# A change to a kernel

A Trainium2 kernel in Tile for eight cores. Each change is traced through the code before it is run; then its result is given, and at the end why.

## The inputs

From the reference program:

~~~python
D_MODEL = 1024
BATCH = 1
SEQ = 1024
DEPTH = 1
GRID_W = 64
CTX_LEN = 256
D_MIX = D_MODEL
D_SSM = D_MIX // 2
SSM_HEADDIM = 64
SSM_HEADS = D_SSM // SSM_HEADDIM
SSM_STATE = 128
SSM_GROUPS = 2
SSM_CONV = 5
SSD_CHUNK = 128
XBC_DIM = D_SSM + 2 * SSM_GROUPS * SSM_STATE
D_CONV = D_MIX - D_SSM
CONV_WIDTH = 31
IN_COLS = D_SSM + XBC_DIM + 2 * SSM_HEADS + 2 * D_CONV
PEER_HEADS = 8
PEER_KEY_DIM = 256
N_KEYS = 128
N_EXPERTS = N_KEYS * N_KEYS
PEER_TOPK = 16
PEER_BLOCK = 128
EPS = 1e-6
kernel_name = "hymba_ssd_conformer_peer_dit_layer"
_first_inputs = setup_float32
~~~

The reference program's inputs, by name, type and shape, before any split over the cores:

~~~text
x: bfloat16 [1, 1024, 1024]
c: bfloat16 [1, 1024]
ctx: bfloat16 [1, 256, 1024]
c_ctx: bfloat16 [1024]
ada_w: bfloat16 [1, 1024, 6144]
ada_b: bfloat16 [1, 6144]
norm1_w: bfloat16 [1, 1024]
norm2_w: bfloat16 [1, 1024]
w_in: bfloat16 [1, 1024, 2576]
ssm_conv_w: bfloat16 [1, 5, 1024]
ssm_conv_b: bfloat16 [1, 1024]
ssm_dt_bias: bfloat16 [1, 2, 8]
ssm_a_log: bfloat16 [1, 2, 8]
ssm_d: bfloat16 [1, 8]
ssm_norm_w: bfloat16 [1, 512]
cfm_conv_w: bfloat16 [1, 31, 512]
cfm_conv_b: bfloat16 [1, 512]
cfm_ln_w: bfloat16 [1, 512]
cfm_ln_b: bfloat16 [1, 512]
w_out: bfloat16 [1, 1024, 1024]
peer_wq: bfloat16 [1, 1024, 2048]
peer_subkeys: bfloat16 [1, 8, 2, 128, 128]
peer_u: bfloat16 [1, 16384, 1024]
peer_v: bfloat16 [1, 16384, 1024]
final_norm_w: bfloat16 [1024]
~~~

## The kernel

This version passes the check below. Parts that the changes do not touch are left out, as marked.

~~~python
import numpy as np
import ml_dtypes
import concourse.bass as bass
import concourse.tile as tile
from concourse import mybir
BF = mybir.dt.bfloat16
F32 = mybir.dt.float32
I32 = mybir.dt.int32
AF = mybir.ActivationFunctionType
OP = mybir.AluOpType
AX = mybir.AxisListType
RG = [list(range(8))]
CAND = [16 // (a + 1) for a in range(8)]
NC = 50
def input_shard_spec():
    ax = ("core_a", "core_b", "hbm")
    return {
        "ada_w": (None, None, ax),
        "ada_b": (None, ax),
        "peer_u": (None, ax, None),
        "peer_v": (None, ax, None),
    }
def _tables():
    i = np.arange(128)
    b = np.zeros((128, 4, 128), np.float32)
# ... lines 26 to 47 left out
def kernel(tc, ins, outs):
    nc = tc.nc
    V, S, G, PE, SP = nc.vector, nc.scalar, nc.gpsimd, nc.tensor, nc.sync
    UNQ = nc.scalar
# ... lines 52 to 59 left out
    with es:
        C = es.enter_context(tc.sbuf_pool(name="const", bufs=1))
        PS = es.enter_context(tc.psum_pool(name="ps", bufs=1))
        P = es.enter_context(tc.sbuf_pool(name="persist", bufs=1))
        def bank(shape, dtype=F32, name="bank", tag="b"):
            return PS.tile(shape, dtype, name=name, tag=tag, bufs=4 if tag == "b" else 2)
        def mm(o, l, r, start, stop):
            PE.matmul(o, l, r, start=start, stop=stop)
        segs, cur = {}, [None, 0]
        def seg(name):
            ins_ = nc.cur_bb.bb.instructions
            if cur[0] is not None:
                segs.setdefault(cur[0], []).extend(ins_[cur[1]:])
            cur[0], cur[1] = name, len(ins_)
        def order(eng, *names, ready=False):
            et = eng.engine
            skip = () if ready else tc._collective_ready_signals
            ls = [[i for i in segs[n] if i.engine == et and i.name not in skip] for n in names]
            ls = [x for x in ls if x]
            for a, b in zip(ls, ls[1:]):
                for i in b:
                    for k in a:
                        tc.add_manual_dep(i, k.name, mybir.DependencyInfo(mybir.DependencyClass.NoSync, mybir.DependencyReason.DATA),
                                          reason="order")
        uid = [0]
        def rsqrt(s0, s1, r, eps):
            uid[0] += 1
            u = uid[0]
            v, y, t = (W.tile([128, 1], F32, name=f"r{c}{u}", tag=f"r{c}1") for c in "vyt")
            V.tensor_scalar(v[r], s0, s1, eps, OP.add, OP.add)
            V.tensor_scalar(y[r].bitcast(I32), v[r].bitcast(I32), -0.5, float(0x5F3759DF), OP.mult, OP.add)
            for _ in range(2):
                V.tensor_tensor(t[r], y[r], y[r], OP.mult)
                V.scalar_tensor_tensor(t[r], t[r], -0.5, v[r], OP.mult, OP.mult)
                V.scalar_tensor_tensor(y[r], t[r], 1.5, y[r], OP.add, OP.mult)
            return y
        cb = C.tile([128, 4, 128], BF, name="cb")
        ci = C.tile([128, 180], I32, name="ci")
        cc = C.tile([128, 16], F32, name="cc")
        ident, iota_b, mskF, mskB = cb[:, 0, :], cb[:, 1, :], cb[:, 2, :], cb[:, 3, :]
        xt = P.tile([128, 1024], BF, name="xt")
        skT = P.tile([128, 16, 128], BF, name="skT")
        xo = P.tile([128, 1024], F32, name="xo")
        g2b = P.tile([128, 1024], BF, name="g2b")
        fwb = P.tile([128, 1024], BF, name="fwb")
        h2T = P.tile([128, 8, 128], BF, name="h2T")
        uvb = P.tile([128, 16384], BF, name="uvb")
        big = P.tile([128, 24576], BF, name="big")
        t16 = P.tile([128, 8192], BF, name="t16")
# ... lines 109 to 119 left out
        M = mx.enter_context(tc.sbuf_pool(name="mixer", bufs=1))
        W = mx.enter_context(tc.sbuf_pool(name="work", bufs=2))
        xw = M.tile([128, 2, 512], BF, name="xw")
        xd = M.tile([128, 2, 512], BF, name="xd")
        ST = M.tile([128, 2, 8, 128], BF, name="ST")
        sc0 = M.tile([128, 128], BF, name="sc0")
        sN = M.tile([128, 128], BF, name="sN")
        sA = M.tile([128, 128], BF, name="sA")
        sB = M.tile([128, 128], BF, name="sB")
        sC = M.tile([17, 256], BF, name="sC")
        sH = M.tile([31, 256], BF, name="sH")
        sD = M.tile([16, 128], BF, name="sD")
        V.memset(sD[:], 0.0)
        xh = W.tile([4, 1024], BF, name="xh", tag="xn", bufs=2)
        rowb = xo[:].bitcast(BF)[0:1, 0:1728]
        srow = M.tile([1, 40], BF, name="srow")
        w_out = M.tile([128, 8, 1024], BF, name="w_out")
# ... lines 137 to 166 left out
        smT = C.tile([128, 50], F32, name="smT")
        ctT = C.tile([128, 22], F32, name="ctT")
        pt = bank([128, 1024], BF)
        PE.transpose(pt[:, 0:22], sc0[0:22, :], cb[0:22, 0, 0:22])
        V.tensor_copy(ctT[:], pt[:, 0:22])
        th = W.tile([128, 16], F32, name="th_c")
        sc2 = C.tile([128, 2, 8], BF, name="sc2")
# ... lines 174 to 180 left out
        hp.__enter__()
        modm = C.tile([128, 6, 2], F32, name="modm")
        moda = C.tile([128, 8, 12], F32, name="moda")
        V.scalar_tensor_tensor(modm[:], pa[:, 0:12].rearrange("p (i c) -> p i c", c=2), 0.5,
                               ctT[:, 16:22].unsqueeze(2).to_broadcast([128, 6, 2]), OP.mult, OP.add)
        hp.__exit__(None, None, None)
        V.tensor_copy(w_x[0:1, 2:6:2, 0], modm[0:1, 0])
        SP.dma_start(w_x[:, 2:4], wv[:, 2:4, 512:1552])
        SP.dma_start(w_x[:, 4:8], wv[:, 4:8, 512:1552])
        def prs(o, ss, eps, V=V):
            p, n = o.shape
            v = W.tile([128, 2], F32, name="pv_", bufs=3)
            V.tensor_scalar(v[0:p, 0:n], ss, eps, None, OP.add)
            quake(o, v[0:p, 0:n], V)
        def quake(o, v, V=V):
            p, n = o.shape
            t = W.tile([128, 2], F32, name="pt_", bufs=3)[0:p, 0:n]
            V.tensor_scalar(o.bitcast(I32), v.bitcast(I32), -0.5, float(0x5F3759DF), OP.mult, OP.add)
            for _ in range(2):
                V.tensor_tensor(t, o, o, OP.mult)
                if V is G:
                    V.tensor_tensor(t, t, v, OP.mult)
                    V.tensor_scalar(t, t, -0.5, 1.5, OP.mult, OP.add)
                    V.tensor_tensor(o, t, o, OP.mult)
                    continue
                V.scalar_tensor_tensor(t, t, -0.5, v, OP.mult, OP.mult)
                V.scalar_tensor_tensor(o, t, 1.5, o, OP.add, OP.mult)
        ssx = C.tile([128, 8], F32, name="ssx")
        rsx = C.tile([128, 8], F32, name="rsx")
        xn = W.tile([128, 1024], BF, name="xn", tag="xn", bufs=2)
        junk = W.tile([128, 1024], BF, name="junk", bufs=1)
        S.activation(junk[:], xt[:], AF.Square, accum_out=ssx[:, 0:1])
        prs(rsx[:, 0:1], ssx[:, 0:1], 1024e-6)
        V.tensor_scalar(xn[:], xt[:], rsx[:, 0:1], 32.0, OP.mult, OP.mult)
        pxs = [bank([128, 4, 128], BF, name="px") for _ in range(2)]
        for k in range(8):
            PE.transpose(pxs[k // 4][:, k % 4, :], xn[:, k * 128:(k + 1) * 128], ident)
        junk = W.tile([128, 1024], BF, name="junk", bufs=1)
        S.activation(junk[0:4], xh[:], AF.Square, accum_out=ssx[0:4, 1:2])
        prs(rsx[0:4, 1:2], ssx[0:4, 1:2], 1024e-6)
        xnh = W.tile([4, 1024], BF, name="xnh", tag="xn", bufs=2)
        V.tensor_scalar(xnh[:], xh[:], rsx[0:4, 1:2], 32.0, OP.mult, OP.mult)
        ph = bank([128, 8, 4], BF, name="ph")
        for k in range(8):
            PE.transpose(ph[:, k, :], xnh[:, k * 128:(k + 1) * 128], cb[0:4, 0, 0:4])
        for q in range(2):
            junk = W.tile([128, 1024], BF, name="junk", bufs=1)
            S.activation(junk[:], ctx[q], AF.Square, accum_out=ssx[:, 2 + q:3 + q])
        prs(rsx[:, 2:4], ssx[:, 2:4], 1024e-6, G)
        with tc.collective(replica_groups=RG, shared_outs=[moda[:]], sems=1) as c1:
            n1 = c1.remote_dma_broadcast_einops(moda[:], modm[:].rearrange("p i c -> p (i c)"),
                                                remote_sem=c1.sems[0], repeat="R p f -> S p R f")
            c1.wait_inc(c1.sems[0], n1, acquire=[moda[:]])
        mod = moda[:].rearrange("p r (i c) -> p (r i) c", c=2)
        pt = bank([128, 1024], BF)
        PE.transpose(pt[:, 0:8], sN[0:8, :], cb[0:8, 0, 0:8])
        n1T = C.tile([128, 8], F32, name="n1T")
        V.tensor_copy(n1T[:], pt[:, 0:8])
        cvT = C.tile([128, 112], F32, name="cvT")
        pt = bank([128, 1024], BF, tag="v")
        PE.transpose(pt[:, 0:40], sB[0:40, :], cb[0:40, 0, 0:40])
        V.tensor_scalar(cvT[:, 0:40], pt[:, 0:40], 0.5, None, OP.mult)
        for j in range(8):
            for k in range(5):
                w1 = cvT[:, k * 8 + j:k * 8 + j + 1]
                if k % 3 == 1:
                    S.activation(dgx[:, j, k], ident, AF.Copy, scale=w1)
                else:
                    V.tensor_scalar(dgx[:, j, k], ident, w1, None, OP.mult)
        pt = bank([128, 1024], BF, tag="u")
        for j in range(2):
            PE.transpose(pt[:, j * 32:j * 32 + 31], sH[:, j * 128:(j + 1) * 128], cb[0:31, 0, 0:31])
        V.tensor_scalar(cvT[:, 40:102].rearrange("p (j k) -> p j k", j=2), pt[:, 0:64].rearrange("p (j k) -> p j k", j=2)[:, :, 0:31], 0.5, None, OP.mult)
        pt = bank([128, 1024], BF, tag="u")
        PE.transpose(pt[:, 0:10], sD[0:10, :], cb[0:10, 0, 0:10])
        V.tensor_scalar(cvT[:, 102:112], pt[:, 0:10], 0.5, None, OP.mult)
        dgc = M.tile([128, 2, 5, 128], BF, name="dgc")
        vvT = C.tile([128, 34], F32, name="vvT")
        pt = bank([128, 1024], BF, tag="u")
        for j in range(2):
            PE.transpose(pt[:, j * 32:j * 32 + 17], sC[:, j * 128:(j + 1) * 128], cb[0:17, 0, 0:17])
        V.tensor_scalar(vvT[:].rearrange("p (j k) -> p j k", j=2), pt[:, 0:64].rearrange("p (j k) -> p j k", j=2)[:, :, 0:17], 0.5, None, OP.mult)
        hlf2 = C.tile([1, 128], BF, name="hlf2")
        one1 = C.tile([35, 128], BF, name="one1")
        hlf1 = C.tile([1, 128], BF, name="hlf1")
        V.memset(hlf1[:], 0.5)
        V.memset(one1[:], 1.0)
        cf = C.tile([128, 5, 128], F32, name="cf")
        triF, triB, sGT, sLT, ones32 = (cf[:, q, :] for q in range(5))
        neg = C.tile([128, 2, 128], BF, name="neg")
# ... lines 271 to 277 left out
        zp = M.tile([128, 2, 18, 64], BF, name="uva")
        V.memset(zp[:, :, 0], 0.0)
        V.memset(zp[:, :, 17], 0.0)
        uph = M.tile([128, 2, 2, 94], BF, name="uph")
        V.memset(uph[:], 0.0)
        xcT = M.tile([128, 2, 260], BF, name="xcT")
# ... lines 284 to 287 left out
        abc = C.tile([128, 16], F32, name="abc")
        dbc = C.tile([128, 8], F32, name="dbc")
# ... lines 290 to 292 left out
        ws1 = C.tile([128, 2, 8], F32, name="ws1")
# ... lines 294 to 303 left out
        uns = [W.tile([128, 1024], BF, name="un", bufs=3) for _ in range(3)]
        for un in uns:
# ... lines 306 to 316 left out
        SP.dma_start(ci[:], d_i[:])
        def diags(dst, src, lo, hi, n):
            for o in range(lo, hi, n):
                m = min(n, hi - o)
                G.tensor_tensor(dst[:, o:o + m], ident.unsqueeze(1).to_broadcast([128, m, 128]),
                                src[:, o:o + m].unsqueeze(2).to_broadcast([128, m, 128]), OP.mult)
# ... lines 323 to 329 left out
        hT = M.tile([128, 8, 132], BF, name="hT")
        seg('hT')
        for k in range(8):
            if k < 4:
                V.tensor_scalar(hT[:, k, 2:130], pxs[0][:, k], ws1[:, 0, k:k + 1], mod[:, k, 0:1], OP.mult, OP.add)
            else:
                S.activation(hT[:, k, 2:130], pxs[1][:, k - 4], AF.Identity, bias=mod[:, k, 0:1], scale=ws1[:, 0, k:k + 1])
        hh = W.tile([128, 8, 4], F32, name="hh", bufs=1)
# ... lines 338 to 346 left out
        for q in range(2):
# ... lines 348 to 350 left out
            xc = W.tile([128, 1024], BF, name="xc", tag="xn", bufs=2)
# ... lines 352 to 354 left out
            for k in range(8):
                PE.transpose(pc[:, k, :], xc[:, k * 128:(k + 1) * 128], ident)
            seg(None)
            pcx.append(pc)
# ... lines 359 to 362 left out
        g1b = M.tile([128, 1024], BF, name="g1b")
        modf = C.tile([128, 16], BF, name="modf")
        V.tensor_copy(modf[:, 0:8], mod[:, 16:24, 0])
        V.tensor_copy(modf[:, 8:16], mod[:, 40:48, 0])
        seg("g1b")
        for w, dst in ((0, g1b),):
            for q in range(2):
                p = bank([128, 512], name="pgb2", tag="u")
# ... lines 371 to 377 left out
        def softplus(o, ps, n):
            ab_ = W.tile([128, 32], F32, name="spa")
            u = W.tile([128, 32], F32, name="spu")
            y = W.tile([128, 32], F32, name="spy")
            e = W.tile([128, 32], F32, name="spe")
            f = W.tile([128, 32], F32, name="spf")
# ... lines 384 to 400 left out
        xbT = M.tile([128, 8, 132], BF, name="xbT")
        for j0 in (0, 3, 6):
# ... lines 403 to 411 left out
            o = xbT[:, j0:j0 + n, :].rearrange("p a b -> p (a b)")
            (S.copy if j0 == 3 else V.tensor_copy)(o, pb[:, 0:n * 132])
            if j0 == 0:
                dt = C.tile([128, 16], F32, name="dt")
                ac = C.tile([128, 16], F32, name="ac")
# ... lines 417 to 422 left out
                acum = C.tile([128, 32], F32, name="acum")
                nac = C.tile([128, 16], F32, name="nac")
                V.tensor_copy(acum[:], pk[:, 0:32])
                V.tensor_scalar(nac[:], acum[:, 0:16], -1.0, None, OP.mult)
                stm = M.tile([128, 8, 132], BF, name="stm")
                ets = C.tile([128, 16], F32, name="ets")
                eac = C.tile([128, 16], F32, name="eac")
                wst = C.tile([128, 16], F32, name="wst")
                t3 = W.tile([128, 16], F32, name="t3", bufs=1)
# ... lines 432 to 436 left out
        def silu2(o, ps, n, tag="th512"):
            t = W.tile([128, 384 if tag == "thc" else 512], F32, name="ths", tag=tag, bufs=1 if tag == "thc" else 2)
            S.activation(t[:, 0:n], ps, AF.Tanh)
            V.scalar_tensor_tensor(o, t[:, 0:n], 1.0, ps, OP.add, OP.mult)
        def conv_t(src, j0, nj, t0, o):
            p = bank([128, 512], name="pcv")
            mm(p[:, 0:nj * 128], hlf1[:], rowb[:, j0 * 128:(j0 + nj) * 128], True, False)
            for j in range(nj):
                for k in range(5):
                    mm(p[:, j * 128:(j + 1) * 128], src[:, j0 + j, t0 + k:t0 + k + 128], dgx[:, j0 + j, k], False, j == nj - 1 and k == 4)
            silu2(o, p[:, 0:nj * 128], nj * 128)
        xs = M.tile([128, 512], BF, name="xs")
        Bn = M.tile([128, 256], BF, name="Bn")
        BCT = M.tile([128, 4, 128], BF, name="BCT")
        conv_t(xbT, 4, 2, 0, Bn[:])
        conv_t(xbT, 0, 4, 0, xs[:])
        def hb(ap):
            return ap.unsqueeze(2).to_broadcast([128, 8, 64])
        v3 = lambda ap: ap.rearrange("p (h c) -> p h c", c=64)
        V.tensor_copy(stm[:, :, 128:132].bitcast(F32), ets[:].rearrange("p (d h) -> p h d", d=2))
        for d in range(2):
            V.tensor_tensor(v3(xw[:, d]), v3(xs[:]), hb(wst[:, d * 8:d * 8 + 8]), OP.mult)
            p = bank([128, 512], name="pst")
            for g in range(2):
                mm(p[:, g * 256:(g + 1) * 256], Bn[:, g * 128:(g + 1) * 128], xw[:, d, g * 256:(g + 1) * 256], True, True)
            (V.tensor_copy if d == 1 else S.copy)(stm[:, :, d * 64:(d + 1) * 64], p[:].rearrange("p (h c) -> p h c", c=64))
        hp.__exit__(None, None, None)
        wo = ins["w_out"][0].rearrange("(k p) c -> p k c", p=128)
        seg("wol")
        V.tensor_copy(w_out[0:1, 0:8:4, 0], stm[0:1, 0, 0:2])
        SP.dma_start(w_out[:, 0:4], wo[:, 0:4])
        SP.dma_start(w_out[:, 4:8], wo[:, 4:8])
        seg(None)
        sk = M.tile([128, 16, 128], BF, name="sk")
        rcv = M.tile([128, 8, 132], BF, name="rcv")
# ... lines 472 to 481 left out
        for i in range(3):
# ... lines 483 to 488 left out
            seg(None)
        pt = bank([128, 1024], BF, tag="u")
        PE.transpose(pt[:, 0:20], sA[0:20, :], cb[0:20, 0, 0:20])
        V.tensor_copy(smT[:, 0:8], pt[:, 0:8])
        lnh = C.tile([128, 12], F32, name="lnh")
        V.tensor_scalar(lnh[:], pt[:, 8:20], 0.5, None, OP.mult)
        catT = M.tile([128, 8, 128], BF, name="catT")
        hp = tc.high_priority(offset=3000)
        hp.__enter__()
        for q in range(2):
            for k in range(8):
                o = hcT[:, k, q * 128:(q + 1) * 128]
                if q == 0:
                    V.tensor_scalar(o, pcx[q][:, k], ws1[:, 1, k:k + 1], mod[:, k, 1:2], OP.mult, OP.add)
                else:
                    S.activation(o, pcx[q][:, k], AF.Identity, bias=mod[:, k, 1:2], scale=ws1[:, 1, k:k + 1])
        pd = bank([128, 512], name="pdc", tag="v")
# ... lines 506 to 510 left out
        dtc = C.tile([128, 2, 16], F32, name="dtc")
        acc = C.tile([128, 2, 16], F32, name="acc")
# ... lines 513 to 521 left out
        wsc = C.tile([128, 4, 8], F32, name="wsc")
        wc = C.tile([128, 4], F32, name="wc")
# ... lines 524 to 531 left out
        hp.__enter__()
        seg('ctx2')
        pxc = bank([128, 2, 256], name="pxc")
        for j, m in ((0, 128), (1, 64)):
            for k in range(8):
                mm(pxc[0:m, j], w_c[:, k, j * 128:j * 128 + m], hcT[:, k], k == 0, k == 7)
            (V.tensor_copy if j == 0 else S.copy)(xcT[0:m, j, 2:258], pxc[0:m, j])
        p = bank([128, 512], name="pcvc")
        for q in range(2):
# ... lines 541 to 546 left out
        xbc = M.tile([128, 2, 192], BF, name="xbc")
# ... lines 548 to 550 left out
        xwc = M.tile([128, 2, 2, 64], BF, name="xwc")
# ... lines 552 to 554 left out
        snd = M.tile([128, 8, 2, 64], BF, name="snd")
# ... lines 556 to 570 left out
        thg = W.tile([128, 512], F32, name="thg", tag="thg", bufs=1)
        um = M.tile([128, 2, 128], BF, name="um")
        seg('um')
        S.activation(thg[:], pgb[:], AF.Tanh, scale=0.5)
        V.scalar_tensor_tensor(um[:].rearrange("p a t -> p (a t)"), thg[:, 256:512], 1.0, pga[:, 256:512], OP.add, OP.mult)
        seg(None)
        seg("c2")
        with tc.collective(replica_groups=RG, shared_outs=[zp[:]], sems=1, stream="c2") as c2:
            n2 = c2.remote_dma_broadcast_einops(zp[:, :, 1:17, :].rearrange("p k r c -> p k (r c)"), um[:],
                                                remote_sem=c2.sems[0], repeat="R p k t -> S p k (R t)")
            c2.wait_inc(c2.sems[0], n2, acquire=[zp[:]])
        seg(None)
        hp.__exit__(None, None, None)
# ... lines 584 to 591 left out
        hp.__enter__()
        seg('rec')
        et = rcv[:, :, 128:132].bitcast(F32)
        for n in range(7):
# ... lines 596 to 601 left out
        sin = M.tile([128, 8, 2, 64], BF, name="sin")
# ... lines 603 to 613 left out
        UT = [k3(u) for u in UTs]
        id2 = M.tile([128, 128], BF, name="id2")
        def put(e, un, eng, ident=ident):
            p = bank([128, 8, 128], BF, name="put", tag="u")
            for k in range(8):
                PE.transpose(p[:, k], un[:, k * 128:(k + 1) * 128], ident)
            (S.copy if eng == 0 else V.tensor_copy)(UT[e], p[:])
        def un_load(q, un, e):
            q.dma_start(un, ins["peer_u"][0, e * 128:(e + 1) * 128, :])
        seg("xd")
        for d in range(2):
            V.tensor_tensor(v3(xd[:, d]), v3(xs[:]), hb(dt[:, d * 8:d * 8 + 8]), OP.mult)
        y0 = fwb[:].bitcast(F32)
        V.tensor_tensor(v3(y0), v3(xs[:]), hb(dbc[:]), OP.mult)
        seg(None)
        for k in range(8):
            seg("fold0" if k < 1 else "fold")
            for q in range(2):
                G.tensor_tensor(w_out[:, k, q * 512:(q + 1) * 512], w_out[:, k, q * 512:(q + 1) * 512], g1b[:, q * 512:(q + 1) * 512], OP.mult)
        seg(None)
        hp = tc.high_priority(offset=2000)
        hp.__enter__()
        seg('prb')
        for d in range(2):
            for q in range(2):
                p = bank([128, 4, 128], name="prb")
                mm(p[:], one1[32:35], rw[:, q * 4:q * 4 + 4, d * 128:(d + 1) * 128], True, False)
                mm(p[:], ident, neg[:, d].unsqueeze(1).to_broadcast([128, 4, 128]), False, True)
                for h in range(4):
                    c = d * 8 + q * 4 + h
                    S.activation(ST[:, d, q * 4 + h], p[:, h], AF.Exp, bias=nac[:, c:c + 1])
        V.memset(hlf2[:], 0.5)
        seg(None)
        seg('pz')
        pz = bank([128, 512], name="pz")
        for k in range(8):
            mm(pz[:], hT[:, k, 2:130], w_z[:, k], k == 0, k == 7)
        thz = W.tile([128, 512], F32, name="thz", tag="th512")
        zs = M.tile([128, 512], BF, name="zs")
        S.activation(thz[:], pz[:], AF.Tanh, scale=0.5)
        V.scalar_tensor_tensor(zs[:], thz[:], 1.0, pz[:], OP.add, OP.mult)
        seg(None)
        seg('pbct')
        p = bank([128, 512], name="pbct")
        for j in range(4):
            o = p[:, j * 128:(j + 1) * 128]
# ... lines 660 to 663 left out
        seg(None)
        seg('pbc')
        pbc = bank([128, 512], name="pbc")
        for g in range(2):
            mm(pbc[:, g * 128:(g + 1) * 128], BCT[:, g], BCT[:, 2 + g], True, True)
        BC = M.tile([128, 2, 128], BF, name="BC")
        S.copy(BC[:].rearrange("p g l -> p (g l)"), pbc[:, 0:256])
        for d in range(2):
            for q in range(2):
                V.tensor_tensor(ST[:, d, q * 4:q * 4 + 4], ST[:, d, q * 4:q * 4 + 4], BC[:, q].unsqueeze(1).to_broadcast([128, 4, 128]), OP.mult)
        seg(None)
        seg('pyd')
        ez = M.tile([128, 2, 512], BF, name="ez")
        for d in range(2):
            V.tensor_tensor(v3(ez[:, d]), v3(zs[:]), hb(eac[:, d * 8:d * 8 + 8]), OP.mult)
        pyd = bank([128, 512], name="pyd")
        for h in range(8):
            for d in range(2):
                mm(pyd[:, h * 64:(h + 1) * 64], ST[:, d, h], xd[:, d, h * 64:(h + 1) * 64], d == 0, d == 1)
        V.tensor_tensor(y0, y0, pyd[:], OP.add)
        V.tensor_tensor(y0, y0, zs[:], OP.mult)
        seg(None)
        hp.__exit__(None, None, None)
        lu = [big[:, 16384 + i * 1024:17408 + i * 1024] for i in range(8)]
        seg("lds")
        lv = big[:, 16384:24576].rearrange("p (e d) -> p e d", e=8)
# ... lines 690 to 699 left out
        with tc.high_priority(offset=4000):
            seg('poff')
            for d in range(2):
                po = bank([128, 512], name="poff")
                for g in range(2):
                    mm(po[:, g * 256:(g + 1) * 256], BCT[:, 2 + g], sin[:, g * 4:g * 4 + 4, d], g == 0, g == 1)
                yt = W.tile([128, 512], F32, name="yt", tag="th512")
                V.tensor_tensor(yt[:], po[:], ez[:, d], OP.mult)
                V.tensor_tensor(y0, y0, yt[:], OP.add)
            seg(None)
            seg('gn')
            gy = y0
            ssg = C.tile([128, 2], F32, name="ssg")
            rg = C.tile([128, 2], F32, name="rg")
            for g in range(2):
                junk = W.tile([128, 1024], BF, name="junk", bufs=1)
                S.activation(junk[:, 0:256], gy[:, g * 256:(g + 1) * 256], AF.Square, accum_out=ssg[:, g:g + 1])
            prs(rg[:], ssg[:], 1024e-6)
            gn = h2T[:].rearrange("p k t -> p (k t)")[:, 512:1024]
            for g in range(2):
                V.tensor_scalar(gn[:, g * 256:(g + 1) * 256], gy[:, g * 256:(g + 1) * 256], rg[:, g:g + 1], 32.0, OP.mult, OP.mult)
            seg(None)
            seg('pgt')
            pgt = bank([128, 4, 128], BF, name="pgt")
            for j in range(4):
                PE.transpose(pgt[:, j], gn[:, j * 128:(j + 1) * 128], ident)
            V.tensor_tensor(catT[:, 0:4], pgt[:], lnh[:, 8:12].unsqueeze(2).to_broadcast([128, 4, 128]), OP.mult)
            seg(None)
        pcf = bank([128, 512], name="pcf", tag="v")
        pch = bank([128, 2, 2, 64], name="pch", tag="v")
        for j in range(2):
            seg("pch%d" % j)
            for k in range(31):
                mm(pch[:, j], dgh[:, j * 31 + k], uph[:, j, :, k:k + 64], k == 0, k == 30)
        seg(None)
        seg('pcf')
        mm(pcf[:], one1[0:1], rowb[:, 1024:1536], True, False)
        cvh = M.tile([128, 256], BF, name="cvh")
        V.tensor_copy(cvh[:], pch[:].rearrange("p a b c -> p (a b c)"))
        for j in range(2):
            mm(pcf[:, j * 128:(j + 1) * 128], cvh[:, j * 128:(j + 1) * 128], ident, False, False)
        for j in range(2):
            for k in range(17):
                mm(pcf[:, 256 + j * 128:384 + j * 128], zp[:, j, k:k + 2, :], dgv[:, j * 17 + k], False, j == 1 and k == 16)
        seg(None)
        seg('ln')
        st = W.tile([128, 6], F32, name="bnst")
        mv = W.tile([128, 2], F32, name="mv")
        rl = W.tile([128, 1], F32, name="rl")
        seg("bn")
        V.bn_stats(st[:], pcf[:])
        seg("ln")
        V.bn_aggr(mv[:], st[:])
        prs(rl[:], mv[:, 1:2], 1e-6)
        ln = h2T[:].rearrange("p k t -> p (k t)")[:, 0:512]
        V.tensor_scalar(ln, pcf[:], mv[:, 0:1], rl[:, 0:1], OP.subtract, OP.mult)
        seg(None)
        seg('plt')
        plt = bank([128, 4, 128], BF, name="plt", tag="v")
        for j in range(4):
            PE.transpose(plt[:, j], ln[:, j * 128:(j + 1) * 128], ident)
        seg(None)
        seg('lt')
        lt = W.tile([128, 4, 128], F32, name="lt", tag="th512")
        ltt = W.tile([128, 4, 128], F32, name="ltt", tag="th512")
        for j in range(4):
            V.tensor_scalar(lt[:, j], plt[:, j], lnh[:, j:j + 1], lnh[:, 4 + j:5 + j], OP.mult, OP.add)
        S.activation(ltt[:], lt[:], AF.Tanh)
        V.scalar_tensor_tensor(catT[:, 4:8].rearrange("p a b -> p (a b)"), ltt[:].rearrange("p a b -> p (a b)"), 1.0,
                               lt[:].rearrange("p a b -> p (a b)"), OP.add, OP.mult)
        seg(None)
        ws2 = C.tile([128, 8], F32, name="ws2")
        V.scalar_tensor_tensor(ws2[:], mod[:, 32:40, 0], 1.0, smT[:, 0:8], OP.add, OP.mult)
        V.tensor_scalar(ws2[:], ws2[:], 32.0, None, OP.mult)
        with tc.high_priority(offset=-2000):
            seg("put0")
            for e in range(3):
                put(e, uns[e], 0)
            seg(None)
        with tc.high_priority(offset=-1000):
            for i, e in enumerate((3, 4, 5, 11, 12, 13, 14, 15)):
                seg("put1" if i < 2 else "pt%d" % e)
                put(e, lu[i], 0 if i < 2 else i % 2)
            seg(None)
        seg("ring")
        ring = [W.tile([128, 1024], BF, name="un", bufs=3) for _ in range(3)]
        for i in range(3):
            un_load(SP, ring[i][:], 6 + i)
        seg(None)
        pops = []
        for q in range(2):
            seg("pops%d" % q)
            p = bank([128, 512], name="pop")
            sl = slice(q * 512, (q + 1) * 512)
            mm(p[:], ident, xt[:, sl], True, False)
            for k in (0, 1, 2, 3):
                mm(p[:], catT[:, k], w_out[:, k, sl], False, False)
            pops.append(p)
        seg(None)
        with tc.high_priority(offset=4000):
            ss2 = C.tile([128, 4], F32, name="ss2")
            seg('popc')
            for q in range(2):
                p = pops[q]
                sl = slice(q * 512, (q + 1) * 512)
                for k in (4, 5, 6, 7):
                    mm(p[:], catT[:, k], w_out[:, k, sl], False, k == 7)
                junk = W.tile([128, 1024], BF, name="junk", bufs=1)
                S.activation(junk[:, 0:512], p[:], AF.Square, accum_out=ss2[:, q:q + 1])
            seg(None)
            seg('n2')
            V.tensor_scalar(ss2[:, 2:3], ss2[:, 0:1], ss2[:, 1:2], 1024e-6, OP.add, OP.add)
            quake(ss2[:, 3:4], ss2[:, 2:3])
            xn2 = W.tile([128, 1024], BF, name="xn2", tag="xn", bufs=2)
            V.tensor_scalar(xn2[:, 0:512], pops[0][:], ss2[:, 3:4], None, OP.mult)
            S.activation(xn2[:, 512:1024], pops[1][:], AF.Copy, scale=ss2[:, 3:4])
            ph2 = [bank([128, 4, 128], BF, name="ph2", tag="v") for _ in range(2)]
            for k in range(8):
                PE.transpose(ph2[k // 4][:, k % 4, :], xn2[:, k * 128:(k + 1) * 128], ident)
            for k in range(8):
                if k < 4:
                    V.tensor_scalar(h2T[:, k], ph2[0][:, k], ws2[:, k:k + 1], mod[:, 24 + k, 0:1], OP.mult, OP.add)
                else:
                    S.activation(h2T[:, k], ph2[1][:, k - 4], AF.Identity, bias=mod[:, 24 + k, 0:1], scale=ws2[:, k:k + 1])
            for q in range(2):
                V.tensor_copy(xo[:, q * 512:(q + 1) * 512], pops[q][:])
            seg(None)
# ... lines 827 to 835 left out
        with tc.high_priority(offset=0):
            for q in range(2):
                seg("psk%d" % q)
                p = bank([128, 8, 128], BF, name="psk", tag="u")
                for k in range(8):
                    PE.transpose(p[:, k], sk[:, q * 8 + k], id2[:])
                S.copy(skT[:, q * 8:(q + 1) * 8], p[:])
                seg(None)
        with tc.high_priority(offset=0):
            for i in range(3):
                seg("pt%d" % (6 + i))
                put(6 + i, ring[i], i % 2, id2[:])
                seg(None)
        for e in (9, 10):
            un = W.tile([128, 1024], BF, name="un", bufs=3)
            un_load(SP, un[:], e)
            seg("pt%d" % e)
            put(e, un, e % 2, id2[:])
            seg(None)
        mx.close()
        R = es.enter_context(tc.sbuf_pool(name="peer", bufs=1, reuse_waits="tile"))
        W = es.enter_context(tc.sbuf_pool(name="work2", bufs=2, reuse_waits="tile"))
        qT = R.tile([128, 16, 128], BF, name="qT", tag="qi")
        for m in range(4):
            p = bank([128, 4, 128], name="pq")
            for i in range(4):
                seg("q%d" % (m * 4 + i))
                for k in range(8):
                    c0 = (m * 4 + i) * 128
                    mm(p[:, i], wq[:, k, c0:c0 + 128], h2T[:, k], k == 0, k == 7)
            seg(None)
            (V.tensor_copy if m % 2 == 0 else S.copy)(qT[:, m * 4:m * 4 + 4], p[:])
        order(V, "hT", "xc")
        order(PE, "pxb0", "pc", "pxb3")
        order(V, "dgv", "rec")
        order(V, "xd", "um", "rec", "pz", "pbct", "pbc", "pyd", "poff", "bn", "gn", "n2")
        order(PE, "ctx2", "phc")
        order(PE, "ctx2", "prb", "pz", "pbct", "pch0", "pbc", "pch1", "pyd", "poff", "pcf", "put0", "pgt", "pops0", "plt", "pops1", "popc", "put1", "n2")
        order(S, "ctx2", "um", "prb")
        order(S, "wsc", "prb")
        order(S, "gn", "put0", "lt", "popc", "put1", "n2")
        order(SP, "rw", "wol", "lv", "sk", "wq", "ring")
        order(G, "fold0", "c2", "c4", "fold")
        order(G, "c4", "c5", ready=True)
        fill = ["pt%d" % e for e in (5, 11, 12, 13, 14, 15)] + ["psk0", "psk1"] + ["pt%d" % e for e in (6, 7, 8, 9, 10)]
        seq = ["n2"]
        for i in range(16):
            seq += ["q%d" % i] + fill[i:i + 1]
        order(PE, *seq)
        order(S, "n2", "pt5")
        order(V, "n2", "pt11")
        sv = R.tile([128, 16, 16], F32, name="sv")
        for m in range(4):
            p = bank([128, 4, 128], name="psc")
            for i in range(4):
                mm(p[:, i], qT[:, m * 4 + i], skT[:, m * 4 + i], True, True)
            pk_ = W.tile([128, 4, 128], I32, name="spk", bufs=1)
            V.scalar_tensor_tensor(pk_[:], p[:].bitcast(I32), -128, ci[:, 0:128].unsqueeze(1).to_broadcast([128, 4, 128]),
                                   OP.bitwise_and, OP.bitwise_or)
            for i in range(4):
                x = pk_[:, i].bitcast(F32)
                a = m * 4 + i
                tm = W.tile([128, 128], F32, name="tm", bufs=4)
                V.max(sv[:, a, 0:8], x)
                V.match_replace(tm[:], sv[:, a, 0:8], x, -3.0e38)
                V.max(sv[:, a, 8:16], tm[:])
        ii = R.tile([128, 256], I32, name="ii")
        i12 = R.tile([128, 8, 2, 16], BF, name="i12")
        V.tensor_scalar(ii[:], sv[:].rearrange("p a b -> p (a b)").bitcast(I32), 127, None, OP.bitwise_and)
        V.tensor_copy(i12[:].rearrange("p a b c -> p (a b c)"), ii[:])
        cand = R.tile([128, 8, NC], F32, name="cand")
# ... lines 907 to 913 left out
        cp = R.tile([128, 8, NC], I32, name="cp")
        V.scalar_tensor_tensor(cp[:], cand[:].bitcast(I32), -256, ci[:, 128:128 + NC].unsqueeze(1).to_broadcast([128, 8, NC]),
                               OP.bitwise_and, OP.bitwise_or)
        best = R.tile([128, 8, 16], F32, name="best")
        for h in range(8):
            x = cp[:, h].bitcast(F32)
            tm = W.tile([128, NC], F32, name="tm2", bufs=4)
# ... lines 921 to 923 left out
        gt = R.tile([128, 8, 16], F32, name="gt")
        gs = R.tile([128, 8], F32, name="gs")
# ... lines 926 to 929 left out
        trp = R.tile([128, 3, 128], BF, name="trp")
        V.tensor_tensor(trp[:, 2].rearrange("p (h k) -> p h k", h=8), gt[:], gs[:].unsqueeze(2).to_broadcast([128, 8, 16]), OP.mult)
        ab = R.tile([128, 2, 128], I32, name="ab")
        abf = R.tile([128, 2, 128], BF, name="abf")
# ... lines 934 to 940 left out
        iot = R.tile([128, 128, 16], BF, name="iot", tag="qi")
# ... lines 942 to 953 left out
        for q in range(3):
            PE.transpose(ptr[:, q], trp[:, q], ident)
        trT = R.tile([128, 3, 128], BF, name="trT")
        V.tensor_copy(trT[:], ptr[:])
        Gr = []
        for j in range(4):
# ... lines 960 to 973 left out
            gr = R.tile([128, 8, 512], BF, name=f"gr{j}")
# ... lines 975 to 979 left out
        A = R.tile([128, 16, 8, 128], BF, name="A")
        UO = (0, 1, 2, 3, 4, 5, 11, 12, 13, 14, 15, 6, 7, 8, 9, 10)
# ... lines 982 to 986 left out
                S.activation(A[:, e, hf * 4:hf * 4 + 4, :], p[:].rearrange("p (r t) -> p r t", r=4), AF.Gelu)
        G.tensor_tensor(g2b[:].rearrange("p (k c) -> p k c", c=128), ident.unsqueeze(1).to_broadcast([128, 8, 128]),
                        modf[:, 8:16].unsqueeze(2).to_broadcast([128, 8, 128]), OP.mult)
        Vt = []
        for e in UO:
            SP.dma_start(UTs[e], ins["peer_v"][0, e * 128:(e + 1) * 128, :])
        Vt = UTs
        SP.dma_start(fwb[:], ins["final_norm_w"][:].partition_broadcast(128))
        G.tensor_scalar(fwb[:], fwb[:], 32.0, None, OP.mult)
        fin = late[:, 8192:16384].rearrange("p (r d) -> p r d", r=8)
        yo = xo
        yf = late[:, 0:2048].bitcast(F32)
        so = R.tile([128, 1024], BF, name="so")
        ssf = R.tile([128, 2], F32, name="ssf")
        mh = R.tile([128, 1], F32, name="mh")
        G.memset(mh[:], -0.5)
        ov = out[0].rearrange("(r j t) d -> j t r d", j=4, t=32)
        def thalf(j, rj, q):
            r = slice(32 * j, 32 * j + 32)
            sl = slice(q * 512, (q + 1) * 512)
            x = rj[:, :, q * 128:(q + 1) * 128]
            seg(f"ts{j}{q}")
            for n in (4, 2):
                V.tensor_tensor(x[:, 0:n], x[:, 0:n], x[:, n:2 * n], OP.add)
            seg(None)
        def tmul(j, rj, q):
            r = slice(32 * j, 32 * j + 32)
            sl = slice(q * 512, (q + 1) * 512)
            x = rj[:, :, q * 128:(q + 1) * 128]
            seg(f"tp{j}{q}")
            p = bank([128, 512], name="pfin")
            for d in range(4):
                for s in range(2):
                    PE.matmul(p[r, d * 128:(d + 1) * 128], x[:, s, d * 32:(d + 1) * 32], g2b[:, (4 * q + d) * 128:(4 * q + d + 1) * 128],
                              start=s == 0, stop=s == 1, tile_position=(0, 32 * j))
            seg(f"tm{j}{q}")
            V.tensor_tensor(yo[r, sl], p[r], xo[r, sl], OP.add)
            S.activation(so[r, sl], yo[r, sl], AF.Square, accum_out=ssf[r, q:q + 1])
            V.tensor_tensor(yf[r, sl], yo[r, sl], fwb[r, sl], OP.mult)
            if q == 0:
                V.tensor_scalar(ssf[r, 0:1], ssf[r, 0:1], 1024e-6, None, OP.add)
            seg(None)
        def tend(j):
            r = slice(32 * j, 32 * j + 32)
            seg(f"te{j}")
            G.tensor_scalar(ssf[r, 1:2], ssf[r, 1:2], ssf[r, 0:1], None, OP.add)
            G.tensor_tensor(ssf[r, 1:2], ssf[r, 1:2], mh[r], OP.pow)
            V.tensor_scalar(so[r], yf[r], ssf[r, 1:2], None, OP.mult)
            seg(f"ag{j}")
            with tc.collective(replica_groups=RG, shared_outs=[fin[r]], sems=1, stream="ag") as cj:
                nj = cj.remote_dma_broadcast_einops(fin[r], so[r], remote_sem=cj.sems[0], repeat="R p f -> S p R f")
                cj.wait_inc(cj.sems[0], nj, acquire=[fin[r]])
            seg(None)
            SP.dma_start(ov[j], fin[r])
        def a2a(j, h, lo, hi):
            sj = e4[j % 2].rearrange("p (r f) -> p r f", r=8)[:, :, lo:hi]
            rj = e4[2 + j % 2].rearrange("p (r f) -> p r f", r=8)[:, :, lo:hi]
            seg(f"a2a{j}{h}")
            with tc.collective(replica_groups=RG, shared_outs=[rj], sems=1, stream=f"a2a{h}") as cj:
                nj = cj.remote_dma_broadcast_einops(rj, sj, remote_sem=cj.sems[0], rearrange="R p S f -> S p R f")
                cj.wait_inc(cj.sems[0], nj, acquire=[rj])
            seg(None)
        RJ = [e4[2 + j % 2].rearrange("p (r f) -> p r f", r=8) for j in range(4)]
        for j in range(4):
# ... lines 1051 to 1056 left out
            for d in range(0, 8, 2):
# ... lines 1058 to 1070 left out
                seg(f"ev{j}{d}")
                (S.copy if d % 4 == 0 or j == 3 and d == 6 else V.tensor_copy)(sj[:, :, d:d + 2, :].rearrange("p r d t -> p d r t"), p[:])
                seg(None)
                if j == 3 and d == 2:
                    a2a(3, 0, 0, 128)
            if j < 3:
                a2a(j, 0, 0, 256)
            else:
                a2a(3, 1, 128, 256)
        tmul(3, RJ[3], 0)
# ... lines 1081 to 1083 left out
        for j in range(1, 4):
            order(PE, f"v{j}4", f"tp{j - 1}0", f"tp{j - 1}1", f"v{j}6")
            order(V, f"ev{j}2", f"ts{j - 1}0", f"ts{j - 1}1", f"tm{j - 1}0", f"tm{j - 1}1", *(["ts30"] if j == 3 else []), f"te{j - 1}", *([f"ev{j}6"] if j < 3 else []))
            order(G, f"ag{j - 1}", f"a2a{j}{j // 3}")
        order(PE, "v36", "tp30")
        order(S, "tm20", "tm21", "ev36")
        order(V, "te2", "tm30", "ts31", "tm31")
~~~

## The check

Each version is built for the chip and then run in the instruction-level simulator with its race detector on. The run must end, and the outputs must be finite and agree with the reference within bounds. A version can fail by a data race, a semaphore race, a deadlock, NaN or inf, wrong values, a read of memory that it has not written, or a refusal by the build. The simulator fills memory that was never written with NaN and refuses most reads of bytes that still belong to an earlier tile. Tile gives a tile its slot at its first write; tiles of one tag take their slots in the order in which the code first writes them, while other ready work may be reordered; a deadlock over slots is found when the kernel is built.

## Change 1, to the kernel above

~~~diff
--- before.py
+++ after.py
@@ -192,6 +192,13 @@
             v = W.tile([128, 2], F32, name="pv_", bufs=3)
             V.tensor_scalar(v[0:p, 0:n], ss, eps, None, OP.add)
             quake(o, v[0:p, 0:n], V)
+        mh = C.tile([128, 2], F32, name="mh")
+        G.memset(mh[:], -0.5)
+        def grs(o, ss, eps):
+            p, n = o.shape
+            v = W.tile([128, 2], F32, name="pv_", bufs=3)
+            G.tensor_scalar(v[0:p, 0:n], ss, eps, None, OP.add)
+            G.tensor_tensor(o, v[0:p, 0:n], mh[0:p, 0:n], OP.pow)
         def quake(o, v, V=V):
             p, n = o.shape
             t = W.tile([128, 2], F32, name="pt_", bufs=3)[0:p, 0:n]
@@ -627,9 +634,10 @@
         V.tensor_tensor(v3(y0), v3(xs[:]), hb(dbc[:]), OP.mult)
         seg(None)
         for k in range(8):
-            seg("fold0" if k < 1 else "fold")
             for q in range(2):
-                G.tensor_tensor(w_out[:, k, q * 512:(q + 1) * 512], w_out[:, k, q * 512:(q + 1) * 512], g1b[:, q * 512:(q + 1) * 512], OP.mult)
+                i = k * 2 + q
+                seg(("fold0" if i < 2 else "fold") if i < 4 else "vf%d" % ((i >= 7) + (i >= 12)))
+                (G if i < 4 else V).tensor_tensor(w_out[:, k, q * 512:(q + 1) * 512], w_out[:, k, q * 512:(q + 1) * 512], g1b[:, q * 512:(q + 1) * 512], OP.mult)
         seg(None)
         hp = tc.high_priority(offset=2000)
         hp.__enter__()
@@ -714,7 +722,7 @@
             for g in range(2):
                 junk = W.tile([128, 1024], BF, name="junk", bufs=1)
                 S.activation(junk[:, 0:256], gy[:, g * 256:(g + 1) * 256], AF.Square, accum_out=ssg[:, g:g + 1])
-            prs(rg[:], ssg[:], 1024e-6)
+            grs(rg[:], ssg[:], 1024e-6)
             gn = h2T[:].rearrange("p k t -> p (k t)")[:, 512:1024]
             for g in range(2):
                 V.tensor_scalar(gn[:, g * 256:(g + 1) * 256], gy[:, g * 256:(g + 1) * 256], rg[:, g:g + 1], 32.0, OP.mult, OP.mult)
@@ -750,7 +758,7 @@
         V.bn_stats(st[:], pcf[:])
         seg("ln")
         V.bn_aggr(mv[:], st[:])
-        prs(rl[:], mv[:, 1:2], 1e-6)
+        grs(rl[:], mv[:, 1:2], 1e-6)
         ln = h2T[:].rearrange("p k t -> p (k t)")[:, 0:512]
         V.tensor_scalar(ln, pcf[:], mv[:, 0:1], rl[:, 0:1], OP.subtract, OP.mult)
         seg(None)
@@ -778,8 +786,8 @@
             seg(None)
         with tc.high_priority(offset=-1000):
             for i, e in enumerate((3, 4, 5, 11, 12, 13, 14, 15)):
-                seg("put1" if i < 2 else "pt%d" % e)
-                put(e, lu[i], 0 if i < 2 else i % 2)
+                seg("pt%d" % e)
+                put(e, lu[i], int(e == 14))
             seg(None)
         seg("ring")
         ring = [W.tile([128, 1024], BF, name="un", bufs=3) for _ in range(3)]
@@ -809,7 +817,7 @@
             seg(None)
             seg('n2')
             V.tensor_scalar(ss2[:, 2:3], ss2[:, 0:1], ss2[:, 1:2], 1024e-6, OP.add, OP.add)
-            quake(ss2[:, 3:4], ss2[:, 2:3])
+            G.tensor_tensor(ss2[:, 3:4], ss2[:, 2:3], mh[:, 0:1], OP.pow)
             xn2 = W.tile([128, 1024], BF, name="xn2", tag="xn", bufs=2)
             V.tensor_scalar(xn2[:, 0:512], pops[0][:], ss2[:, 3:4], None, OP.mult)
             S.activation(xn2[:, 512:1024], pops[1][:], AF.Copy, scale=ss2[:, 3:4])
@@ -868,22 +876,22 @@
         order(V, "hT", "xc")
         order(PE, "pxb0", "pc", "pxb3")
         order(V, "dgv", "rec")
-        order(V, "xd", "um", "rec", "pz", "pbct", "pbc", "pyd", "poff", "bn", "gn", "n2")
+        order(V, "xd", "um", "rec", "vf0", "pz", "vf1", "pbct", "vf2", "pbc", "pyd", "poff", "bn", "gn", "n2")
         order(PE, "ctx2", "phc")
-        order(PE, "ctx2", "prb", "pz", "pbct", "pch0", "pbc", "pch1", "pyd", "poff", "pcf", "put0", "pgt", "pops0", "plt", "pops1", "popc", "put1", "n2")
+        order(PE, "ctx2", "prb", "pz", "pbct", "pch0", "pbc", "pch1", "pyd", "poff", "pcf", "put0", "pgt", "plt", "pt3", "pops0", "pt4", "pops1", "pt5", "popc", "pt11", "pt12", "pt13", "n2")
         order(S, "ctx2", "um", "prb")
         order(S, "wsc", "prb")
-        order(S, "gn", "put0", "lt", "popc", "put1", "n2")
+        order(S, "gn", "put0", "pt3", "lt", "pt4", "pt5", "popc", "pt11", "pt12", "pt13", "n2")
         order(SP, "rw", "wol", "lv", "sk", "wq", "ring")
         order(G, "fold0", "c2", "c4", "fold")
         order(G, "c4", "c5", ready=True)
-        fill = ["pt%d" % e for e in (5, 11, 12, 13, 14, 15)] + ["psk0", "psk1"] + ["pt%d" % e for e in (6, 7, 8, 9, 10)]
+        fill = ["pt%d" % e for e in (14, 15)] + ["psk0", "psk1"] + ["pt%d" % e for e in (6, 7, 8, 9, 10)]
         seq = ["n2"]
         for i in range(16):
             seq += ["q%d" % i] + fill[i:i + 1]
         order(PE, *seq)
-        order(S, "n2", "pt5")
-        order(V, "n2", "pt11")
+        order(S, "n2", "pt15")
+        order(V, "n2", "pt14")
         sv = R.tile([128, 16, 16], F32, name="sv")
         for m in range(4):
             p = bank([128, 4, 128], name="psc")
@@ -998,8 +1006,6 @@
         yf = late[:, 0:2048].bitcast(F32)
         so = R.tile([128, 1024], BF, name="so")
         ssf = R.tile([128, 2], F32, name="ssf")
-        mh = R.tile([128, 1], F32, name="mh")
-        G.memset(mh[:], -0.5)
         ov = out[0].rearrange("(r j t) d -> j t r d", j=4, t=32)
         def thalf(j, rj, q):
             r = slice(32 * j, 32 * j + 32)
@@ -1030,7 +1036,7 @@
             r = slice(32 * j, 32 * j + 32)
             seg(f"te{j}")
             G.tensor_scalar(ssf[r, 1:2], ssf[r, 1:2], ssf[r, 0:1], None, OP.add)
-            G.tensor_tensor(ssf[r, 1:2], ssf[r, 1:2], mh[r], OP.pow)
+            G.tensor_tensor(ssf[r, 1:2], ssf[r, 1:2], mh[r, 0:1], OP.pow)
             V.tensor_scalar(so[r], yf[r], ssf[r, 1:2], None, OP.mult)
             seg(f"ag{j}")
             with tc.collective(replica_groups=RG, shared_outs=[fin[r]], sems=1, stream="ag") as cj:
~~~

### Trace

1. Hunks in diff order.
 - Hunk 1: adds `mh = C.tile([128, 2], F32)`, a GpSimd memset to -0.5, and `grs`, which takes a `pv_` tile (work pool, 3 slots).
 - Hunk 2: the 16 products of `w_out` with `g1b`. i = 0..3 stay on GpSimd (`fold0`, `fold`), and i = 4..15 go to VectorE as `vf0`, `vf1`, `vf2`.
 - Hunks 3 and 4: `rg` and `rl` come from `grs` instead of `prs`.
 - Hunk 5: the eight middle `put` calls become `pt3`..`pt15`, with copies on ScalarE except e = 14. PSUM tag `u`, 2 slots.
 - Hunk 6: `ss2[:, 3:4]` by a GpSimd pow.
 - Hunk 7: new order lists for VectorE, PE and ScalarE, and a shorter `fill`.
 - Hunks 8 and 9: the late `mh` tile and memset go; `tend` reads `mh[r, 0:1]`.

2. `mh`: who writes it before its first read? `G.memset(mh[:], -0.5)` covers all [128, 2], and every use is traced later: `mh[0:p, 0:n]`, `mh[:, 0:1]`, `mh[r, 0:1]`. The tile lives in the const pool, which stays open after `mx.close()`, so `tend` still sees it. For `tend(1)` the operands are `ssf[32:64, 1:2]` and `mh[32:64, 0:1]`, both [32, 1] with the same start partition. Tile orders the memset before each reader. Space grows by one small tile in the const pool and shrinks by one in the peer pool; the full total cannot be formed because tiles are left out.

3. Are the GpSimd operands legal? The Trainium skill's page on PSUM says GpSimd cannot touch PSUM. `ssg` and `rg` are const tiles. `mv` and `rl` are work tiles. `ss2` is a const tile. All are SBUF. `pcf` and `pops` stay with VectorE and ScalarE. The op pair, `tensor_scalar` add then `tensor_tensor` with `OP.pow`, is the form `tend` already issues on GpSimd.

4. Are the values the same? `prs` adds eps and runs two Newton steps towards v^-0.5; `grs` adds the same eps and raises to -0.5. For `gn`, o is [128, 2] and so are `v[0:p, 0:n]` and `mh[0:p, 0:n]`. For `rl`, n = 1. For `n2`, the input already holds `ss2[0] + ss2[1] + 1024e-6`, and no eps is added twice. The factor 32.0 stays in the consumers (`gn`, `ws2`). A sum of squares plus eps is positive, so pow gives a finite number, nearer the exact root than the old one.

5. Consecutive GpSimd instructions: does the pow read stale `v`? The skill's GPSIMD page warns that the cores are not ordered against each other when one reads partitions another wrote. Here each partition reads only its own row of `v`, and Tile also tracks this read after write. VectorE's reads of `rg`, `rl` and `ss2[:, 3:4]` are cross-engine dependencies that Tile covers with semaphores.

6. Fold split by hand. i = 0, 1 (k = 0): `fold0`. i = 2, 3 (k = 1): `fold`. i = 4..6: `(i >= 7) + (i >= 12)` = 0, `vf0`. i = 7..11: `vf1`. i = 12..15: `vf2`. Each (k, q) half is written once, so every block is multiplied exactly once. The source dtype, shape and in-place form are unchanged, and both tensor inputs start at partition 0, so no VectorE quadrant mismatch arises.

7. Do the readers wait for the folds? `pops` reads `w_out[:, 0..3]`, and `popc` reads 4..7. Both are traced after the loop, so Tile gives them dependencies on the GpSimd and VectorE writers. The writers in turn follow the DMAs `w_out[:, 0:4]` and `w_out[:, 4:8]`.

8. VectorE order: `rec`, `vf0`, `pz`, `vf1`, `pbct`, `vf2`, `pbc`, `pyd`. Can a cycle form? `vf0` needs `w_out` (DMA after the `stm` copy) and `g1b`, both traced well before `rec`. Nothing in `rec`, `pz`, `pbct` or `pbc` as printed reads `w_out`. `vf1` waits on VectorE's `pz`, which needs `pz` matmuls on `hT` and `w_z`. The only consumers of `vf*` are `pops` and `popc`, which PE has after `poff`. The `pz` bank in tag `b` is held a little longer, but what releases it does not need another `b` bank. The edges run one way.

9. GpSimd queue: could a pow sit in front of a collective that it needs? The `gn` pow depends on `y0`, hence on `poff`, `sin` and `rec`. The `ln` pow depends on `pcf`, which reads `zp` from `c2` and sits after `poff` on PE. A GpSimd instruction is therefore placed after what it depends on, and the local part of those collectives precedes it. `c5` has edges only after `c4`; its body is left out, and no printed input of `gn`, `ln` or `n2` names it.

10. Slots of `pv_`. First writes come in code order, `gn` then `ln`, both now on GpSimd. `ln` (`pcf`) follows `poff` on PE, and `gn` needs `poff` only, so `gn`'s pair does not wait for `ln`'s. Three slots hold two tiles; earlier users are `prs` results long consumed.

11. PE order against tag `u` (2 slots). Code order: e = 0, 1, 2, 3, 4, 5, 11, 12, 13, 14, 15, `psk0`, `psk1`, 6, 7, 8, 9, 10. PE order: `put0`, `pgt`, `plt`, `pt3`, `pops0`, `pt4`, `pops1`, `pt5`, `popc`, `pt11`, `pt12`, `pt13`, `n2`, `q0`, `pt14`, `q1`, `pt15`, `q2`, `psk0`, and so on. The two agree.

12. Slot waits against ScalarE's order `gn, put0, pt3, lt, pt4, pt5, popc, pt11, pt12, pt13, n2`.
 - `pt3` needs e = 1's copy, in `put0`: done earlier.
 - `pt5` needs `pt3`'s copy, which stands before `lt`.
 - `pt11` needs `pt4`'s copy, after `lt`; `lt` needs `plt`, already earlier on PE.
 - `pt13` needs `pt11`'s copy, after ScalarE's `popc`, whose matmuls precede `pt11` on PE.
 - `pt14` needs `pt12`'s copy, before `n2`.
 - `psk0` needs `pt14`'s copy, on VectorE after `n2`; PE's `n2` is already past.
 No wait points backward.

13. Moving `plt` ahead of `pops0`: tag `v` holds `pcf`, `pch`, then `plt`, `ph2`, `ph2`. `plt` takes the slot `pch` frees after the `cvh` copy. The `ph2` tiles need `pcf` (freed by `ln`) and `plt` (freed by `lt` on VectorE). Both precede `popc`, since `catT[:, 4:8]` comes from `lt`. `pgt` and both `pops` share tag `b` in code order as before.

14. `pt11`..`pt13` now copy into `UT[11..13]` before `n2`. Could they overwrite something `n2` or `q0` still reads? The views behind `UTs` and `wq` are on left-out lines. `n2` reads `pops`, `ss2`, `xn2`, `ws2`, `mod`, all separate tiles. Had `wq` overlapped, `UT[5]` and the other fills placed between the `q` steps would have met it already. The sources `lu[3..6]` come from the `lv` load, ahead of `wq` and `ring` in the SP order.

15. `fill` is now 9 entries against 16 `q` steps; with `pt3`..`pt13` in the main list and `pt14`, `pt15` here, every `pt` name appears once in PE's lists. `put1` no longer exists and no list still names it, so `segs[n]` meets no missing key; `vf0..2` and all `pt` names are created before `order` runs.

16. Weighing. Values, operand legality and tracked dependencies hold. The riskiest new access is the transposes and copies of `pt11`..`pt13` ahead of `n2`, with their slot waits; the ScalarE list, which puts `pt4` and `pt5` before `popc` and the rest before `n2`, closes those waits. A hidden overlap of `UTs` or a tight SBUF total remains possible but is not shown. The forecast is that the version should pass.

Verdict before the run: it passes the check (chance of passing: 81 in 100).

### Result

The version passed the check.

## Why change 1 passed

A near version deadlocked:

~~~text
concourse.bass_interp.DeadlockException: Deadlock detected!
Tile un_1433 (needed by I-1434, InstDMACopy from kernel.py::629) is waiting for a slot of tag 'un' (without tag= or offset=, a tile's tag is its name) of pool 'work' (bufs=3); all of that tag's slots are held by un_1320, un_1321, un_1322.
If the tiles on a line above must be live at the same time, raise bufs= for their tag or give some of them another tag.
Core 0, ins I-1205, InstActivation from kernel.py::775 deadlocked waiting for instruction I-1269, InstTensorCopy from kernel.py::627 to start in instruction I-1205
[cut]
~~~

From that version to this one:

~~~diff
--- before.py
+++ after.py
@@ -787,5 +787,5 @@
         with tc.high_priority(offset=-1000):
             for i, e in enumerate((3, 4, 5, 11, 12, 13, 14, 15)):
-                seg("put1" if i < 2 else "pt%d" % e)
+                seg("pt%d" % e)
                 put(e, lu[i], int(e == 14))
             seg(None)
@@ -879,8 +879,8 @@
         order(V, "xd", "um", "rec", "vf0", "pz", "vf1", "pbct", "vf2", "pbc", "pyd", "poff", "bn", "gn", "n2")
         order(PE, "ctx2", "phc")
-        order(PE, "ctx2", "prb", "pz", "pbct", "pch0", "pbc", "pch1", "pyd", "poff", "pcf", "put0", "pgt", "plt", "pt5", "pops0", "pt11", "pops1", "pt12", "popc", "put1", "pt13", "n2")
+        order(PE, "ctx2", "prb", "pz", "pbct", "pch0", "pbc", "pch1", "pyd", "poff", "pcf", "put0", "pgt", "plt", "pt3", "pops0", "pt4", "pops1", "pt5", "popc", "pt11", "pt12", "pt13", "n2")
         order(S, "ctx2", "um", "prb")
         order(S, "wsc", "prb")
-        order(S, "gn", "put0", "pt5", "lt", "pt11", "pt12", "popc", "put1", "pt13", "n2")
+        order(S, "gn", "put0", "pt3", "lt", "pt4", "pt5", "popc", "pt11", "pt12", "pt13", "n2")
         order(SP, "rw", "wol", "lv", "sk", "wq", "ring")
         order(G, "fold0", "c2", "c4", "fold")
~~~

The place most likely to break is the manual order of the `put` blocks against the slots of tag `u` (two slots). Tiles of one tag are first written in code order, and the loop runs `(3, 4, 5, 11, 12, 13, 14, 15)`. The line that keeps it right is the PE list `"plt", "pt3", "pops0", "pt4", "pops1", "pt5", "popc", "pt11", "pt12", "pt13", "n2"`, with ScalarE's `"put0", "pt3", "lt", "pt4", "pt5", "popc", "pt11", ...`: both follow that order, so each slot wait points to a copy already ahead.

The near version put e = 3, 4 in `put1` and ordered `pt5`, `pt11`, `pt12` and `popc` before it. The tile of `pt5` comes after the tiles of 3 and 4 in tag `u`. Those were held behind `popc`, while `pt5` had to precede them: a cycle.

The message fits: I-1205 is the Tanh of `lt` on ScalarE, waiting for the start of I-1269, a copy in `put`; ScalarE's list, with `pt5` directly before `lt`, makes it the copy of `pt5`, which `int(e == 14)` leaves on ScalarE. The waiting `un` tile (the load in `un_load`) is likely downstream, since `ring` or later loads need the `un` slots that earlier `put` transposes release.

On a chip. No chip run of this version is shown, and a pass in the simulator leaves that open.

The trace in hindsight. The forecast was right. Steps 11 and 12 decided it: they recounted tag `u` with two slots and compared code order with the PE and ScalarE lists, which is where the near version fails. One detail of step 14 is false: `pt11`..`pt13` read `lu[3]`, `lu[4]` and `lu[5]`, while `lu[6]` belongs to `pt14`; nothing in the forecast rests on it. Steps 8, 9 and 14 rested partly on left-out lines (`rec`, `c5`, the views behind `UTs`); the pass settles those doubts, and the space doubt of step 2.

Counting from the printed hunk header, kernel.py::775 is the Tanh of `lt`. There ScalarE had `"put0", "pt5", "lt"`: `lt` waits for the copy of `pt5`, whose slot needs `put1`, ordered after `popc`, whose matmuls need `catT[:, 4:8]` from `lt`. The `un` wait likely only follows.

To carry over. When manual order lists move blocks that share a slot tag, check that every engine's list keeps that tag's code order, and that no block waits for a slot whose release is ordered behind something needing that block.
